# A change to a kernel

A Trainium2 kernel in Tile. Each change is traced through the code before it is run; then its result is given, and at the end why.

## The inputs

From the reference program:

~~~python
D_MODEL = 1024
BATCH = 1
SEQ = 4096
DEPTH = 1
ATTN_WIDTH = D_MODEL // 2
HGRN_WIDTH = D_MODEL - ATTN_WIDTH
MIX_WIDTH = ATTN_WIDTH + HGRN_WIDTH
ATTN_HEAD_DIM = 64
ATTN_HEADS = ATTN_WIDTH // ATTN_HEAD_DIM
HGRN_EXPAND = 128
HGRN_HEADS = HGRN_WIDTH // HGRN_EXPAND
DILATED_PATTERNS = ((128, 1), (512, 4), (2048, 16))
ATTN_BLOCK = 128
ROPE_THETA = 500000.0
ROPE_DIMS = ATTN_HEAD_DIM // 4
HGRN_CHUNK = 64
NORM_EPS = 1e-6
IN_COLS = 4 * ATTN_WIDTH + 4 * HGRN_WIDTH
kernel_name = "hymba_dilated_attn_hgrn2_hybrid"
_first_inputs = setup_inputs
_narrow_inputs = setup_inputs
_drawn_inputs = setup_inputs
def setup_inputs(seed: int = 0) -> dict:
    key = jax.random.key(seed)
    ks = jax.random.split(key, 10)
    x = jax.random.normal(ks[0], (BATCH, SEQ, D_MODEL), jnp.float32)
    offset = jax.random.randint(ks[1], (BATCH, 1), 0, 4096, dtype=jnp.int32)
    positions = (offset + jnp.arange(SEQ, dtype=jnp.int32)[None, :]).astype(jnp.int32)
    w_in = jax.random.normal(ks[2], (DEPTH, D_MODEL, IN_COLS), jnp.float32) * D_MODEL ** -0.5
    w_out = jax.random.normal(ks[3], (DEPTH, MIX_WIDTH, D_MODEL), jnp.float32) * MIX_WIDTH ** -0.5
    mix_norm_w = 1.0 + 0.02 * jax.random.normal(ks[4], (DEPTH, D_MODEL), jnp.float32)
    attn_out_norm_w = 1.0 + 0.02 * jax.random.normal(ks[5], (DEPTH, ATTN_WIDTH), jnp.float32)
    hgrn_out_norm_w = 1.0 + 0.02 * jax.random.normal(ks[6], (DEPTH, HGRN_WIDTH), jnp.float32)
    hgrn_lb_raw = 0.1 * jax.random.normal(ks[7], (DEPTH + 1, HGRN_WIDTH), jnp.float32)
    final_norm_w = 1.0 + 0.02 * jax.random.normal(ks[8], (D_MODEL,), jnp.float32)
    return {"x": x, "positions": positions, "w_in": w_in, "w_out": w_out,
            "mix_norm_w": mix_norm_w, "attn_out_norm_w": attn_out_norm_w,
            "hgrn_out_norm_w": hgrn_out_norm_w, "hgrn_lb_raw": hgrn_lb_raw,
            "final_norm_w": final_norm_w}
def setup_inputs(seed=0):
    import zlib
    import numpy as np
    out = dict(_first_inputs(seed))
    spreads = {}
    factors = {}
    for name, (base, spread) in spreads.items():
        noise = np.random.default_rng([zlib.crc32(name.encode()), seed]).standard_normal(out[name].shape)
        drawn = base * np.exp(spread * noise) if base else spread * noise
        out[name] = __import__('jax').numpy.asarray(drawn.astype(out[name].dtype))
    for name, factor in factors.items():
        out[name] = (out[name] * factor).astype(out[name].dtype)
    return out
def setup_inputs(seed=0):
    out = dict(_narrow_inputs(seed))
    wider = {'mix_norm_w': 3.6,
     'attn_out_norm_w': 8.65,
     'hgrn_out_norm_w': 8.59,
     'hgrn_lb_raw': 12.0,
     'final_norm_w': 3.37}
    for name, times in wider.items():
        mean = out[name].mean()
        out[name] = (mean + times * (out[name] - mean)).astype(out[name].dtype)
    return out
def setup_inputs(seed=0):
    import zlib
    import numpy as np
    out = dict(_drawn_inputs(seed))
    spreads = {}
    factors = {}
    for name, (base, spread) in spreads.items():
        noise = np.random.default_rng([zlib.crc32(name.encode()), seed]).standard_normal(out[name].shape)
        drawn = base * np.exp(spread * noise) if base else spread * noise
        out[name] = __import__('jax').numpy.asarray(drawn.astype(out[name].dtype))
    for name, factor in factors.items():
        out[name] = (out[name] * factor).astype(out[name].dtype)
    return out
~~~

## The kernel

This version passes the check below. Parts that the changes do not touch are left out, as marked.

~~~python
from contextlib import ExitStack
import numpy as np
import concourse.bacc as bacc
import concourse.bass as bass
import concourse.tile as tile
from concourse import mybir
from concourse._compat import with_exitstack
from concourse.bass_utils import run_bass_kernel_spmd
F32 = mybir.dt.float32
F32R = mybir.dt.float32r
I32 = mybir.dt.int32
U8 = mybir.dt.uint8
AF = mybir.ActivationFunctionType
ALU = mybir.AluOpType
AX = mybir.AxisListType
PSUM = bass.MemoryType.PSUM
DRAM = bass.MemoryType.DRAM
S = 4096
D = 1024
NB = 32
KT = 8
NH = 8
EPS = 1e-6
NEG = -1e30
TWO_PI = 6.283185307179586
# ... lines 26 to 28 left out
MAGIC = 12582912.0
BIG = 1.0e19
ORDER = ["A0", "A1", "A2", "A3", "H0", "H1", "H2", "H3"]
def cols(t, r, d, j, n, p=slice(None)):
    return t[p].rearrange("p (g r u) -> p r g u", r=d, u=8)[:, r, 16 * j : 16 * (j + n)]
@with_exitstack
def layer(ctx: ExitStack, tc: tile.TileContext, x, xT, xP, pos, w_in, w_out, nw, anw, hnw, lbraw, fnw,
          ident_in, mask_in, trih_in, invf_in, out):
    nc = tc.nc
    V, A, G, T = nc.vector, nc.scalar, nc.gpsimd, nc.tensor
    dma = nc.sync.dma_start
    const = ctx.enter_context(tc.tile_pool(name="const", bufs=1))
    dram = ctx.enter_context(tc.tile_pool(name="scratch", bufs=1, space=DRAM))
    qk_d = [dram.tile([128, 4, S], F32, name=f"qk_d{p}") for p in range(4)]
    v_d = [dram.tile([S, 2, 128], F32, name=f"v_d{p}") for p in range(4)]
    xh_d = [dram.tile([4, 128, 1024], F32, name=f"xh_d{t}") for t in range(NB // 2)]
    sg_d = dram.tile([S, 512], F32, name="sg_d")
    y_d = dram.tile([S, D], F32, name="y_d")
    ml_d = dram.tile([NH, 2, 2, S], F32, name="ml_d")
    omlb_d = dram.tile([1, 512], F32, name="omlb_d")
    rstd_d = dram.tile([1, S], F32, name="rstd_d")
    ident = const.tile([128, 128], F32, name="ident")
    mask = const.tile([128, 3, 256], F32, name="mask")
    caus = const.tile([128, 128], U8, name="caus")
    nwt = const.tile([128, KT], F32, name="nwt")
    nnwt = const.tile([128, KT], F32, name="nnwt")
    mid = ExitStack()
    wp = mid.enter_context(tc.tile_pool(name="wp", bufs=8))
    xp = mid.enter_context(tc.tile_pool(name="xp", bufs=2))
    one = ExitStack()
    p1p = one.enter_context(tc.tile_pool(name="p1p", bufs=2))
    ssq = p1p.tile([128, NB], F32, name="ssq", bufs=1)
    rstd = p1p.tile([128, NB], F32, name="rstd", bufs=1)
    rcos = p1p.tile([128, NB, 16], F32, name="rcos", bufs=1)
    rsin = p1p.tile([128, NB, 16], F32, name="rsin", bufs=1)
    rstdn = const.tile([128, NB], F32, name="rstdn")
    dma(nwt, nw)
    V.tensor_scalar(nnwt, nwt, -1.0, None, op0=ALU.mult)
    def rotary_tables():
        su = p1p.tile([128, 2, 512], F32, name="C", bufs=3).rearrange("p g c -> p (g c)")
# ... lines 69 to 72 left out
        V.tensor_copy(pf, pt)
        V.tensor_tensor(ang, pf.unsqueeze(2).to_broadcast([128, NB, 8]), inv.unsqueeze(1).to_broadcast([128, NB, 8]),
                        op=ALU.mult)
        V.tensor_scalar(kk, ang, 1.0 / TWO_PI, MAGIC, op0=ALU.mult, op1=ALU.add)
        V.tensor_scalar(kk, kk, MAGIC, None, op0=ALU.subtract)
        for c in (C1, C2, C3):
            V.scalar_tensor_tensor(ang, kk, -c, ang, op0=ALU.mult, op1=ALU.add)
        lim = 3.1415925
        V.tensor_scalar(kk, ang, TWO_PI / 4, None, op0=ALU.add)
        V.tensor_scalar(wrap, kk, TWO_PI / 2, -TWO_PI, op0=ALU.is_gt, op1=ALU.mult)
        V.tensor_tensor(kk, kk, wrap, op=ALU.add)
        for t in (ang, kk):
            V.tensor_scalar(t, t, lim, -lim, op0=ALU.min, op1=ALU.max)
        A.activation(rsin[:, :, 8:16], ang, AF.Sin)
        V.tensor_scalar(rsin[:, :, 0:8], rsin[:, :, 8:16], -1.0, None, op0=ALU.mult)
        for n in range(2):
            A.activation(rcos[:, :, 8 * n : 8 * n + 8], kk, AF.Sin)
    def constants():
        trih = p1p.tile([128, 128], F32, name="trih", tag="gvA", bufs=1)
        for t, src in ((ident, ident_in), (mask, mask_in), (trih, trih_in)):
            dma(t, src)
        V.tensor_scalar(caus, trih, 0.0, None, op0=ALU.is_gt)
    def lower_bounds():
        lb = p1p.tile([4, 2, 128], F32, name="lb", tag="sg")
        mx = p1p.tile([4, 128], F32, name="lbm", bufs=1)
        dma(lb, lbraw.rearrange("t (h e) -> h t e", h=4))
        V.tensor_max(mx, lb[:, 0], lb[:, 1])
        for t in range(2):
            V.tensor_sub(lb[:, t], lb[:, t], mx)
        A.activation(lb, lb, AF.Exp)
        V.tensor_add(mx, lb[:, 0], lb[:, 1])
        V.reciprocal(mx, mx)
        V.tensor_mul(mx, mx, lb[:, 1])
        dma(omlb_d.rearrange("o (h e) -> (o h) e", h=4), mx)
    def rsqrt(pool, u, n, scale, eps, tag):
        m = pool.tile([128, n], F32, name=tag + "m")
        V.tensor_scalar(m, u, scale, eps, op0=ALU.mult, op1=ALU.add)
        r = pool.tile([128, n], F32, name=tag + "r")
        A.activation(r, m, AF.Ln)
        A.activation(r, r, AF.Exp, scale=-0.5)
        q = pool.tile([128, n], F32, name=tag + "q")
        V.tensor_mul(q, r, r)
        V.tensor_mul(q, q, m)
        V.tensor_scalar(q, q, -0.5, 1.5, op0=ALU.mult, op1=ALU.add)
        V.tensor_mul(r, r, q)
        return r
    def after(i, j):
        tc.add_manual_dep(i.ins, j.ins.name, mybir.DependencyInfo(mybir.DependencyClass.NoSync, mybir.DependencyReason.DATA),
                          reason="order of accumulation groups in a bank")
    def fetch_w(g, k, rp, tag, bufs):
        raw = rp.tile([128, 512], F32, name=tag, bufs=bufs)
        dma(raw, w_in[g, k])
        return raw
    def load_w(g, raws=()):
        for k in range(KT):
            raw = raws[k] if k < len(raws) else fetch_w(g, k, xp, "raw", 3)
            hi = wp.tile([128, 512], F32R, name="whi", bufs=8)
            lo = wp.tile([128, 512], F32R, name="wlo", bufs=8)
            for c, s in ((slice(0, 128), nnwt), (slice(128, 512), nwt)):
                A.activation(hi[:, c], raw[:, c], AF.Copy, scale=s[:, k : k + 1])
                V.scalar_tensor_tensor(lo[:, c], raw[:, c], s[:, k : k + 1], hi[:, c].bitcast(F32),
                                       op0=ALU.mult, op1=ALU.subtract)
            yield hi, lo
    def split_tile(src, lo_eng, pool, tag, bufs):
        t = pool.tile([128, 1024], F32R, name=tag, bufs=bufs)
        hi, lo = t[:, 0:512], t[:, 512:1024]
        A.activation(hi, src, AF.Copy)
        lo_eng.tensor_tensor(lo, src, hi.bitcast(F32), op=ALU.subtract)
        return t
    def parts(t):
        return t[:, 0:512], t[:, 512:1024]
    def project(X, W):
        ps = ps_t.tile([128, 512], F32, name="att")
        for k in range(KT):
            hi, lo = X[k // 4]
            c = slice((k % 4) * 128, (k % 4 + 1) * 128)
            whi, wlo = W[k]
            T.matmul(ps, hi[:, c], whi, start=(k == 0), stop=False)
            T.matmul(ps, hi[:, c], wlo, start=False, stop=False)
            T.matmul(ps, lo[:, c], whi, start=False, stop=(k == KT - 1))
        return ps
    def load_pair(t, g):
        res = []
        with tc.high_priority():
            for q in range(4):
                if g == 4:
                    raw = xp.tile([128, 512], F32, name="raw", bufs=3)
                    dma(raw, xP[t, :, q * 512 : (q + 1) * 512])
                    xs = split_tile(raw, G, xp, "xs", 5)
                    dma(xh_d[t][q], xs.bitcast(F32))
                else:
                    xs = xp.tile([128, 1024], F32R, name="xs", bufs=5)
                    dma(xs.bitcast(F32), xh_d[t][q])
                res.append(parts(xs))
        return res
    def accumulate(groups):
        first = None
        for k in range(KT):
            for g, (o, pairs) in enumerate(groups):
                for n, (l, r) in enumerate(pairs(k)):
                    m = T.matmul(o, l, r, start=first is None, stop=(k == KT - 1 and g == len(groups) - 1 and n == 2))
                    if first is None:
                        first = m
                    elif k == 0 and n == 0:
                        after(m, first)
    def project_T(X, W):
        ps = ps_p.tile([128, 512], F32, name="proj")
        def pairs(c):
            def f(k):
                xs = slice(k % 2 * 256, k % 2 * 256 + 256)
                (xh, xl), (wh, wl) = X[k // 2], W[k]
                return (wh[:, c], xh[:, xs]), (wh[:, c], xl[:, xs]), (wl[:, c], xh[:, xs])
            return f
        accumulate([(ps[:, 256 * n : 256 * (n + 1)], pairs(slice(128 * n, 128 * (n + 1)))) for n in range(2)])
        return ps
    def project_N(X, W):
        ps = ps_p.tile([128, 512], F32, name="proj")
        def pairs(n):
            def f(k):
                a = k % 2 * 256 + n * 128
                xs, c = slice(a, a + 128), slice(256, 512)
                (xh, xl), (wh, wl) = X[k // 2], W[k]
                return (xh[:, xs], wh[:, c]), (xh[:, xs], wl[:, c]), (xl[:, xs], wh[:, c])
            return f
        accumulate([(ps[:, 256 * n : 256 * (n + 1)], pairs(n)) for n in range(2)])
        return ps
    def row_stats(t):
        s2 = p1p.tile([128, 2, 2], F32, name="s2")
        for i in range(2):
            for h in range(2):
                xr = xp.tile([128, 512], F32, name="raw", bufs=3)
                dma(xr, x[(2 * t + i) * 128 : (2 * t + i + 1) * 128, h * 512 : (h + 1) * 512])
                A.activation(xr, xr, AF.Square, accum_out=s2[:, i, h : h + 1])
        V.tensor_add(ssq[:, 2 * t : 2 * t + 2], s2[:, :, 0], s2[:, :, 1])
        r = rsqrt(p1p, ssq[:, 2 * t : 2 * t + 2], 2, 1.0 / D, EPS, "rs")
        V.tensor_copy(rstd[:, 2 * t : 2 * t + 2], r)
    def sigm(e):
        V.tensor_scalar(e, e, BIG, 1.0, op0=ALU.min, op1=ALU.add)
        A.activation(e, e, AF.Ln)
        A.activation(e, e, AF.Exp, scale=-1.0)
    def attn_rows(P, b, C, gv):
        bs = slice(b * 128, (b + 1) * 128)
        t2 = p1p.tile([128, 2, 4, 16], F32, name="rot")
        c = C[:, :, 0:256].rearrange("p g (q e) -> p g q e", q=4)
        for n in range(2):
            sn = rsin[:, b : b + 1, 8 * n : 8 * n + 8].unsqueeze(1).to_broadcast([128, 2, 4, 8])
            V.tensor_mul(t2[:, :, :, 8 * n : 8 * n + 8], c[:, :, :, 8 - 8 * n : 16 - 8 * n], sn)
        c16 = c[:, :, :, 0:16]
        V.tensor_mul(c16, c16, rcos[:, b : b + 1, :].unsqueeze(1).to_broadcast([128, 2, 4, 16]))
        V.tensor_add(c16, c16, t2)
        hl = p1p.tile([128, 2, 2, 128], F32R, name="hl")
# ... lines 224 to 228 left out
        pt_ = ps_x.tile([128, 512], F32, name="tr")
        for g in range(2):
            for q in range(2):
                T.transpose(pt_[:, g * 256 + q * 128 : g * 256 + (q + 1) * 128], C[:, g, q * 128 : (q + 1) * 128], ident)
        st = p1p.tile([128, 2, 4, 128], F32R, name="stk")
        p4 = pt_.rearrange("p (g n c) -> p g n c", g=2, n=2)
        A.activation(st[:, :, 0:2], p4, AF.Copy)
        V.tensor_sub(st[:, :, 2:4], p4, st[:, :, 0:2].bitcast(F32))
        for g in range(2):
            dma(qk_d[2 * P + g][:, :, bs], st[:, g].bitcast(F32))
        e = p1p.tile([128, 2, 128], F32, name="sg")
        A.activation(e, C[:, :, 384:512], AF.Exp, scale=-1.0)
        sigm(e)
        V.tensor_mul(e, e, C[:, :, 384:512])
        V.tensor_mul(e, e, gv)
        dma(sg_d[bs, P * 256 : (P + 1) * 256], e.rearrange("p g c -> p (g c)"))
    hst = {}
    def load_vec(pool, p):
        c = slice(p * 128, (p + 1) * 128)
        v0 = pool.tile([128, 128], F32, name="gv0H", bufs=1)
        dma(v0, hnw[:, c].partition_broadcast(128))
        v1 = pool.tile([128, 2], F32, name="gv1", bufs=2)
        dma(v1[:, 0:1], omlb_d[:, c].rearrange("o c -> c o"))
        V.tensor_scalar(v1[:, 1:2], v1[:, 0:1], -1.0, None, op0=ALU.mult)
        return v0, v1
    def hgrn_gates(t, ps):
        omlb, nomlb = hvec[1][:, 0:1], hvec[1][:, 1:2]
        rb = hp.tile([128, 256], F32, name="hrb", bufs=1)
        dma(rb, rstd_d[:, t * 256 : (t + 1) * 256].partition_broadcast(128))
        z = hp.tile([128, 2, 256], F32, name="hz", bufs=1)
        e = hp.tile([128, 2, 256], F32, name="he", bufs=1)
        V.tensor_tensor(z, ps.rearrange("p (a c) -> p a c", a=2), rb.unsqueeze(1).to_broadcast([128, 2, 256]), op=ALU.mult)
        A.activation(e, z, AF.Exp, scale=-1.0)
        sigm(e)
        G.tensor_tensor(z[:, 1], z[:, 1], e[:, 1], op=ALU.mult)
        cum = hp.tile([128, 256], F32, name="hcum", bufs=1)
        A.activation(cum, e[:, 0], AF.Ln, scale=nomlb, bias=1.0)
        V.tensor_tensor_scan(cum, keep, cum, 0.0, op0=ALU.mult, op1=ALU.add)
        c2 = cum.rearrange("p (n c) -> p n c", n=2)
        V.scalar_tensor_tensor(c2, c2[:, :, 127:128].to_broadcast([128, 2, 128]), -0.5, c2, op0=ALU.mult, op1=ALU.add)
        ea = hp.tile([128, 256], F32, name="hea", bufs=2)
        A.activation(ea, cum, AF.Exp)
        A.activation(cum, cum, AF.Exp, scale=-1.0)
        qd = hp.tile([128, 256], F32, name="hqd", bufs=2)
        G.tensor_tensor(qd, z[:, 1], ea, op=ALU.mult)
        kd = hp.tile([128, 256], F32, name="hkd", bufs=2)
        V.scalar_tensor_tensor(kd, e[:, 0], omlb, cum, op0=ALU.mult, op1=ALU.mult)
        return qd, kd, ea
    def hgrn_values(t, ps):
        n0 = 2 * t % 4
        if n0 == 0:
            hst["gv"] = hp.tile([128, 4, 256], F32, name="hgv", bufs=2)
            hst["ss"] = hp.tile([128, 4], F32, name="hss", bufs=2)
        gv = hst["gv"][:, n0 : n0 + 2]
        for n in range(2):
            b = 2 * t + n
            A.activation(gv[:, n], ps[:, 256 * n : 256 * (n + 1)], AF.Copy, scale=rstdn[:, b : b + 1])
        e = hp.tile([128, 2, 128], F32, name="heg", bufs=1)
        A.activation(e, gv[:, :, 0:128], AF.Exp, scale=-1.0)
        sigm(e)
        G.tensor_tensor(gv[:, :, 0:128], gv[:, :, 0:128], e, op=ALU.mult)
        G.tensor_tensor(gv[:, :, 0:128], gv[:, :, 0:128], hvec[0].unsqueeze(1).to_broadcast([128, 2, 128]), op=ALU.mult)
    def hgrn_block(hh, b, qd, kd, g):
        st = hst
        vo = st["gv"][:, b % 4, 128:256]
        p = ps_h.tile([128, 512], F32, name=f"hp{b % 2 + 1}")
        T.transpose(p[:, 0:128], kd, ident)
        k = hp.tile([128, 128], F32, name="hk", bufs=2)
        A.activation(k, p[:, 0:128], AF.Copy)
        T.matmul(p[0:64, 0:128], kd[:, 0:64], qd, start=True, stop=True)
        T.matmul(p[64:128, 64:128], kd[:, 64:128], qd[:, 64:128], start=True, stop=True)
        att = atts[b % 2]
        V.copy_predicated(att, caus, p[:, 0:128])
        kv = T.matmul(p[:, 128:256], k, vo, start=True, stop=True)
        po = p[:, 256:384]
        o1 = T.matmul(po, att, vo, start=True, stop=(b == 0))
        after(o1, kv)
        if b > 0:
            sp = hp.tile([128, 128], F32, name="hs", bufs=2)
            V.tensor_scalar(sp, st["R"], st["g"], g, op0=ALU.mult, op1=ALU.mult)
            T.matmul(po, qd, sp, start=False, stop=True)
        R = hp.tile([128, 128], F32, name="hR", bufs=2)
        if b > 0:
            V.tensor_add(R, p[:, 128:256], sp)
        else:
            V.tensor_copy(R, p[:, 128:256])
        st["R"], st["g"] = R, g
        A.activation(vo, po, AF.Copy)
        A.activation(p[:, 384:512], vo, AF.Square, accum_out=st["ss"][:, b % 4 : b % 4 + 1])
        if b % 4 == 3:
            r = rsqrt(hp, st["ss"], 4, 1.0 / 128, EPS, "hr")
            gv = st["gv"]
            for i in range(4):
                V.scalar_tensor_tensor(gv[:, i, 128:256], gv[:, i, 128:256], r[:, i : i + 1], gv[:, i, 0:128],
                                       op0=ALU.mult, op1=ALU.mult)
            b0 = b - 3
            yv = y_d[b0 * 128 : (b0 + 4) * 128, 512 + hh * 128 : 512 + (hh + 1) * 128].rearrange("(i r u) c -> i u r c", r=16, u=8)
            for i in range(4):
                dma(yv[i], gv[:, i, 128:256])
    def load_qk(h, c0, n):
        cs = slice(c0, c0 + n)
        qk = qk_d[h // 2][64 * (h % 2) : 64 * (h % 2) + 64]
        for t, u0, u1 in ((KH, 1, 1), (KL, 3, 3), (QS, 0, 2)):
            dma(t[0:64, cs].bitcast(F32), qk[:, u0, cs])
            dma(t[64:128, cs].bitcast(F32), qk[:, u1, cs])
    def queries(d, r, j0):
        if d == 1:
            return QS[:, 128 * j0 : 128 * (j0 + 4)]
        q = tp.tile([128, 512], F32R, name="qc", bufs=2)
        if d == 16:
            v = QS.rearrange("p (g r u) -> p r g u", r=16, u=8)[:, r : r + 2]
            G.tensor_copy(q.rearrange("p (r g u) -> p r g u", r=2, u=8), v)
        else:
            G.tensor_copy(q.rearrange("p (g u) -> p g u", u=8), cols(QS, r, d, j0, 4))
        return q
    def score(h, d, r, j0, q, ml, loc):
        ps = ps_t.tile([128, 512], F32, name="att")
        pt = tp.tile([128, 512], F32, name="pt", bufs=5)
        off = 0
        parts = []
        for j in (j0, j0 + 1):
            nk = 2 if j else 1
            o = ps[:, off : off + 128 * nk]
            ks = (r, d, j - nk + 1, nk)
            T.matmul(o, q[:, j % 2 * 128 : (j % 2 + 1) * 128], cols(KH, *ks), start=True, stop=False)
            T.matmul(o, q[:, j % 2 * 128 : (j % 2 + 1) * 128], cols(KL, *ks), start=False, stop=True)
            parts.append((j, nk, o, off))
            off += 128 * nk
        for j, nk, o, off in parts:
            if d == 1:
                m, l = ml[:, 0, j, 2:3], ml[:, 1, j, 2:3]
            else:
                c = j * d + r
                m, l = ml[:, 0, c : c + 1], ml[:, 1, c : c + 1]
            p_ = pt[:, off : off + 128 * nk]
            V.tensor_tensor_reduce(out=p_, in0=o, in1=mask[:, (1, 4, 16).index(d), 256 - 128 * nk : 256], scale=-0.125, scalar=3e38,
                                   op0=ALU.add, op1=ALU.min, accum_out=m)
            A.activation(p_, p_, AF.Exp, scale=-1.0, bias=m, accum_out=l)
            for k in range(nk):
                loc[(j - nk + 1 + k, j)] = pt[:, off + 128 * k : off + 128 * (k + 1)]
    def flip(d, j0, nb, loc):
        units = [(k, q) for k in (j0, j0 + 1) for q in (k, k + 1) if q < nb]
        w = 128 * len(units)
        ps = ps_t.tile([128, 512], F32, name="att")
        for n, u in enumerate(units):
            T.transpose(ps[:, n * 128 : (n + 1) * 128], loc[u], ident)
        ph = tp.tile([128, 512], F32R, name="ph", bufs=4)
        pl = tp.tile([128, 512], F32R, name="pl", bufs=4)
        A.activation(ph[:, :w], ps[:, :w], AF.Copy)
        V.tensor_sub(pl[:, :w], ps[:, :w], ph[:, :w].bitcast(F32))
        return {u: (ph, pl, n * 128) for n, u in enumerate(units)}
    def weigh(seq, out):
        po = ps_o.tile([128, 512], F32, name="po")
        steps = [(v, pp[:, o : o + 128 * n], c, n) for (v, (ph, pl, o), c, n) in seq for pp in (ph, pl)]
        for s, (v, rh, c, n) in enumerate(steps):
            T.matmul(po[:, 128 * c : 128 * (c + n)], v, rh, start=(s == 0), stop=(s == len(steps) - 1))
        return po
    def other(po, o, c=slice(0, 512)):
        t = tp.tile([128, 512], F32, name="pot", bufs=2)
        A.activation(t[o : o + 64, c], po[64 - o : 128 - o, c], AF.Copy)
        return t[o : o + 64, c]
    def exchange(h, di, ml, nat):
        d = (16, 4)[di]
        md = ml_d[h, di]
        ps = ps_t.tile([64, 128], F32, name="att")
        T.transpose(ps, ml.rearrange("i q c -> i (q c)"), ident)
        mt = tp.tile([64, 128], F32, name="mt", tag="mr", bufs=1)
        V.tensor_copy(mt, ps)
        for q in range(2):
            if d == 16:
                mv = md[q].rearrange("(j g r u) -> j r g u", g=16, r=d, u=8)
                for j in range(2):
                    dma(mv[j], mt[32 * q + 16 * j : 32 * q + 16 * (j + 1)].rearrange("r (g u) -> r g u", u=8))
            else:
                mv = md[q].rearrange("(j g r u) -> r j g u", g=16, r=d, u=8)
                for r in range(d):
                    dma(mv[r], mt[32 * q + r : 32 * (q + 1) : d].rearrange("j (g u) -> j g u", u=8))
        mr = tp.tile([32, 2, 128], F32, name="mr", tag="mr", bufs=1)
        dma(mr, md.rearrange("q (b i) -> b q i", i=128))
        return mr
    def arrive(di, mr, nat):
        ps = ps_t.tile([128, 2, 32], F32, name="att")
        for q in range(2):
            T.transpose(ps[:, q], mr[:, q], ident[0:32, 0:32])
        V.tensor_copy(nat[:, :, :, di], ps)
    def head(h):
        p, i = h // 2, h % 2
        nat = tp.tile([128, 2, NB, 3], F32, name="nat", bufs=2)
        pend = []
        for di, d in enumerate((16, 4, 1)):
            nb = NB // d
            sv = v_d[p].rearrange("(j g r u) q c -> r j g u q c", g=16, r=d, u=8)
            ml = nat if d == 1 else tp.tile([128, 2, NB], F32, name="ml", bufs=1)
            loc = {}
            ready = []
            for r in range(d):
                loc[r] = {}
                for j in range(0, nb, 2):
                    ready.append(("s", r, j))
            flips = [(r, j, min(j + 2, nb - 2)) for r in range(d) for j in range(0, nb, 2)]
            fl, carry, grp = {}, None, []
            vh = None
            for n in range(len(ready) + 2):
# ... lines 432 to 438 left out
                while flips and flips[0][0] * (nb // 2) + flips[0][2] // 2 <= done:
                    r, j, _ = flips.pop(0)
                    first = (j % 4 == 0) if d != 16 else (r % 2 == 0)
                    if first:
                        vh = tp.tile([128, 4, 128], F32R, name="vh", bufs=3)
# ... lines 444 to 483 left out
                    if g % 2 == 0:
                        o1 = tp.tile([128, 512], F32, name="o1", bufs=2)
# ... lines 486 to 499 left out
    def finish(h, b0, o1, nat):
        bs = slice(b0 * 128, (b0 + 8) * 128)
        sg = tp.tile([128, 8, 64], F32, name="sgt", bufs=1)
        dma(sg, sg_d[bs, 64 * h : 64 * h + 64].rearrange("(i p) c -> p i c", p=128))
        nm, ls = nat[:, 0, b0 : b0 + 8], nat[:, 1, b0 : b0 + 8]
        top = tp.tile([128, 8], F32, name="top", bufs=1)
        V.tensor_reduce(top, nm, axis=AX.X, op=ALU.min)
        wt = tp.tile([128, 8, 3], F32, name="wt", bufs=1)
        V.tensor_sub(wt, top.unsqueeze(2).to_broadcast([128, 8, 3]), nm)
        A.activation(wt, wt, AF.Exp)
        dw = tp.tile([128, 8, 3], F32, name="dw", bufs=1)
        V.tensor_mul(dw, wt, ls)
        den = tp.tile([128, 8], F32, name="den", bufs=1)
        V.reduce_sum(den, dw, axis=AX.X)
        V.tensor_mul(den, den, den)
        pr = tp.tile([128, 8, 3, 64], F32, name="pr", bufs=1)
        for u in range(4):
            ps = ps_t.tile([128, 2, 3, 64], F32, name="att")
# ... lines 518 to 528 left out
        sq = pr[:, :, 0]
        A.activation(sq, num, AF.Square)
        ss = tp.tile([128, 8], F32, name="nss", bufs=1)
        V.reduce_sum(ss, sq, axis=AX.X)
        V.scalar_tensor_tensor(ss, den, 64 * EPS, ss, op0=ALU.mult, op1=ALU.add)
        r = rsqrt(tp, ss, 8, 1.0 / 64, 0.0, "nr")
        G.tensor_tensor(num, num, r.unsqueeze(2).to_broadcast([128, 8, 64]), op=ALU.mult)
# ... lines 536 to 538 left out
    HEAD_COST = 48 * 2 + 24 + 4 * 4.5
    def attention():
        for c0 in range(0, S, 1024):
            load_qk(0, c0, 1024)
            yield 0.0
        for h in range(NH):
            yield from head(h)
    def take(budget):
        while budget > 0 and queue:
            c = next(queue[0], None)
            if c is None:
                queue.pop(0)
            else:
                budget -= c
        return budget
    psq = ExitStack()
    ps_m = psq.enter_context(tc.tile_pool(name="ps_m", bufs=5, space=PSUM))
    ps_x = psq.enter_context(tc.tile_pool(name="ps_x", bufs=3, space=PSUM))
    w1 = one.enter_context(tc.tile_pool(name="w1", bufs=20))
    def plain_w(P, j):
        res = []
        for k in range(4):
            raw = fetch_w(2 * P, 4 * j + k, xp, "raw", 3)
            hi = wp.tile([128, 512], F32R, name="whi", bufs=8)
            lo = wp.tile([128, 512], F32R, name="wlo", bufs=8)
            s = nwt[:, 4 * j + k : 4 * j + k + 1]
            A.activation(hi, raw, AF.Copy, scale=s)
            V.scalar_tensor_tensor(lo, raw, s, hi.bitcast(F32), op0=ALU.mult, op1=ALU.subtract)
            res.append((hi, lo))
        return res
    def summed_w(P, W):
        W.update({n: [None] * 4 for n in ("T1", "T2", "T3", "T4", "B22")})
        for k in range(4):
            B = []
            for j in range(2):
                tag, shape, bufs, dt = ("stk", [128, 2, 4, 128], 2, F32R) if 2 * k + j in (3, 4) else ("C", [128, 2, 512], 3, F32)
                r = p1p.tile(shape, dt, name=tag, bufs=bufs)
# ... lines 576 to 583 left out
            def unit(name, src):
                W[name][k] = parts(split_tile(src, V, w1, "tw", 20))
            unit("B22", b22)
            V.tensor_tensor(b11, b12, b11, op=ALU.subtract)
            t2 = p1p.tile([128, 512], F32, name="tmp", bufs=2)
# ... lines 589 to 595 left out
    def load_unit(t, then=None):
        a, X = {}, {}
        for i, j in ((0, 0), (1, 0), (1, 1), (0, 1)):
            a[i, j] = p1p.tile([128, 512], F32, name="xr", bufs=5)
            dma(a[i, j], xT[2 * t + i, :, j * 512 : (j + 1) * 512])
        def split(name, src, eng):
            X[name] = parts(split_tile(src, eng, *((p1p, "ss", 3) if name in ("S2", "S3", "S4") else (xp, "xs", 5))))
# ... lines 603 to 605 left out
        s1 = p1p.tile([128, 512], F32, name="tmp", bufs=2)
        G.tensor_tensor(s1, a[1, 1], a[1, 0], op=ALU.add)
        s2 = p1p.tile([128, 512], F32, name="tmp", bufs=2)
# ... lines 609 to 612 left out
        V.tensor_tensor(a[1, 0], a[0, 0], a[1, 0], op=ALU.subtract)
# ... lines 614 to 617 left out
        return X
    def half(ps, X, W, start=True):
        for k in range(4):
            c = slice(k * 128, (k + 1) * 128)
            (hi, lo), (whi, wlo) = X, W[k]
            T.matmul(ps, hi[:, c], whi, start=start and k == 0, stop=False, skip_group_check=not start)
            T.matmul(ps, hi[:, c], wlo, start=False, stop=False, skip_group_check=not start)
            T.matmul(ps, lo[:, c], whi, start=False, stop=(k == 3), skip_group_check=not start)
    def plain_products(t, X, W, C0, third=True):
        pa = ps_m.tile([128, 512], F32, name="m")
        half(pa, X["A11"], W["B11"])
        u2 = p1p.tile([128, 512], F32, name="u2", bufs=2)
        A.activation(u2, pa, AF.Copy)
        pe = None
        if third:
            pe = ps_m.tile([128, 512], F32, name="m")
            half(pe, X["S4"], W["B22"])
        half(pa, X["A12"], W["B21"], start=False)
        A.activation(C0[:, 0], pa, AF.Copy, scale=rstd[:, 2 * t : 2 * t + 1])
        return u2, pe
    def unit_rows(P, t, X, W, gv, C0, begun):
        u2, pe = begun
        b0, b1 = 2 * t, 2 * t + 1
        C1 = p1p.tile([128, 2, 512], F32, name="C", bufs=3)
        if pe is None:
            pe = ps_m.tile([128, 512], F32, name="m")
            half(pe, X["S4"], W["B22"])
        pb = ps_m.tile([128, 512], F32, name="m")
        half(pb, X["S2"], W["T2"])
        V.tensor_tensor(u2, pb, u2, op=ALU.add)
        pc = ps_m.tile([128, 512], F32, name="m")
        half(pc, X["S1"], W["T1"])
        u4 = p1p.tile([128, 512], F32, name="u4", bufs=1)
        V.tensor_tensor(u4, pc, u2, op=ALU.add)
        V.tensor_tensor(C0[:, 1], pe, u4, op=ALU.add)
        A.activation(C0[:, 1], C0[:, 1], AF.Copy, scale=rstd[:, b0 : b0 + 1])
        pd = ps_m.tile([128, 512], F32, name="m")
        half(pd, X["S3"], W["T3"])
        V.tensor_tensor(C1[:, 1], pd, u4, op=ALU.add)
        half(pd, X["A22"], W["T4"], start=False)
        V.tensor_tensor(C1[:, 0], pd, u2, op=ALU.add)
        A.activation(C1, C1, AF.Copy, scale=rstd[:, b1 : b1 + 1])
        attn_rows(P, b0, C0, gv)
        attn_rows(P, b1, C1, gv)
    def row_tile():
        return p1p.tile([128, 2, 512], F32, name="C", bufs=3)
    rotary_tables()
    W = {"B11": plain_w(0, 0)}
    def tables_done():
        tc.strict_bb_all_engine_barrier()
        A.preload_act_table_set("natural_log_exp_and_others")
    X = load_unit(0, tables_done)
# ... lines 670 to 672 left out
    for P in range(2):
        if P:
            W = {"B11": plain_w(1, 0), "B21": plain_w(1, 1)}
            summed_w(1, W)
        gv = p1p.tile([128, 2, 128], F32, name="gvA", bufs=1)
        dma(gv, anw[:, P * 256 : (P + 1) * 256].rearrange("o (g c) -> o g c", g=2).partition_broadcast(128))
        early = None
        for t in range(NB // 2):
            if not P and t != 1:
                row_stats(t)
            if early:
                C0, begun = early
                early = None
            else:
                C0 = row_tile()
                begun = plain_products(t, X, W, C0)
            Xn = load_unit((t + 1) % (NB // 2)) if (P, t) != (1, NB // 2 - 1) else None
            if (P, t) == (0, 0):
                row_stats(1)
                C0n = row_tile()
                early = C0n, plain_products(1, Xn, W, C0n, third=False)
            unit_rows(P, t, X, W, gv, C0, begun)
            X = Xn
            if (P, t) == (0, 3):
                lower_bounds()
            if (P, t) == (1, 2):
                pr_ = ps_x.tile([128, 512], F32, name="tr")
                T.transpose(pr_[0:32, 0:128], rstd, ident)
                rr = p1p.tile([32, 128], F32, name="rr", bufs=1)
                V.tensor_copy(rr.rearrange("b (u r) -> b r u", r=16), pr_[0:32, 0:128].rearrange("b (r u) -> b r u", u=8))
                T.transpose(pr_[:, 128:160], rr, ident[0:32, 0:32])
                V.tensor_copy(rstdn, pr_[:, 128:160])
                dma(rstd_d.rearrange("o (b p) -> (o b) p", p=128), rr)
    one.close()
    psq.close()
    ps_p = ctx.enter_context(tc.tile_pool(name="ps_p", bufs=1, space=PSUM))
    ps_t = ctx.enter_context(tc.tile_pool(name="ps_t", bufs=4, space=PSUM))
    ps_o = ctx.enter_context(tc.tile_pool(name="ps_o", bufs=1, space=PSUM))
    ps_h = ctx.enter_context(tc.tile_pool(name="ps_h", bufs=1, space=PSUM))
    two = ExitStack()
    big = two.enter_context(tc.tile_pool(name="big", bufs=1))
    tp = two.enter_context(tc.tile_pool(name="tp", bufs=2))
    QS = big.tile([128, S], F32R, name="QS")
    KH = big.tile([128, S], F32R, name="KH")
    KL = big.tile([128, S], F32R, name="KL")
    OA = big.tile([128, S], F32, name="OA")
    queue = [attention()]
    rate = NH * HEAD_COST / (4 * NB - 20)
    left = 0.0
    three = ExitStack()
    hp = three.enter_context(tc.tile_pool(name="hp", bufs=1))
    atts = []
    for i in range(2):
        t = hp.tile([128, 128], F32, name=f"att{i}", bufs=1)
        V.memset(t, 0.0)
        atts.append(t)
    keep = hp.tile([128, 256], F32, name="keep", bufs=1)
    V.memset(keep, 1.0)
    V.memset(keep[:, 0:256:128], 0.0)
    X = load_pair(0, 4)
    W = list(load_w(4))
    for _ in range(4):
        next(queue[0])
    for g in range(4, 8):
        hvec = load_vec(hp, g - 4)
        for t in range(NB // 2):
            qd, kd, ea = hgrn_gates(t, project_T(X, W))
            hgrn_values(t, project_N(X, W))
            if (g, t) != (7, NB // 2 - 1):
                X = load_pair((t + 1) % (NB // 2), g + (t + 1) // (NB // 2))
            for n in range(2):
                c = slice(128 * n, 128 * (n + 1))
                hgrn_block(g - 4, 2 * t + n, qd[:, c], kd[:, c], ea[:, 128 * n + 127 : 128 * n + 128])
                left = take(left + rate)
        if g < 7:
            W = list(load_w(g + 1))
    def fetch_wo(n, k, rp, tag, bufs):
        raw = rp.tile([128, 512], F32, name=tag, bufs=bufs)
        dma(raw, w_out[k * 128 : (k + 1) * 128, n * 512 : (n + 1) * 512])
        return raw
    def split_wo(raw, hi, lo):
        A.activation(hi, raw, AF.Copy)
        V.tensor_sub(lo, raw, hi.bitcast(F32))
        return hi, lo
    def load_y(b):
        res = []
        for hf in range(2):
            yt = xp.tile([128, 512], F32, name="raw", bufs=3)
            dma(yt, y_d[b * 128 : (b + 1) * 128, hf * 512 : (hf + 1) * 512])
            pt_ = ps_h.tile([128, 512], F32, name=f"hp{hf + 1}")
            for k in range(4):
                c = slice(k * 128, (k + 1) * 128)
                T.transpose(pt_[:, c], yt[:, c], ident)
            res.append(parts(split_tile(pt_, V, xp, "xs", 5)))
        return res
    WO = [[], []]
    for k in range(KT):
        raw = fetch_wo(0, k, xp, "raw", 3)
        WO[0].append(split_wo(raw, wp.tile([128, 512], F32R, name="whi", bufs=8), wp.tile([128, 512], F32R, name="wlo", bufs=8)))
    three.close()
    fp = two.enter_context(tc.tile_pool(name="fp", bufs=2))
    raws = [fetch_wo(1, k, fp, "woraw", 4) for k in range(4)]
    fnwt = fp.tile([128, D], F32, name="fnwt", bufs=1)
    dma(fnwt, fnw.partition_broadcast(128))
    take(10 ** 9)
    Y = [load_y(0), load_y(1)]
    ps0 = [project(Y[0], WO[0]), project(Y[1], WO[0])]
    w1hi = big.tile([128, S], F32R, name="w1hi", tag="QS")
    w1lo = big.tile([128, S], F32R, name="w1lo", tag="KH")
    xr4 = big.tile([128, S], F32, name="xr4", tag="KL")
    for k in range(KT):
        raw = raws[k] if k < 4 else fetch_wo(1, k, fp, "woraw", 4)
        c = slice(k * 512, (k + 1) * 512)
        WO[1].append(split_wo(raw, w1hi[:, c], w1lo[:, c]))
    xrs = {}
    def residual(b, n, ps):
        if b not in xrs:
            xrs[b] = xr4[:, b % 4 * D : (b % 4 + 1) * D]
            dma(xrs[b], x[b * 128 : (b + 1) * 128, :])
        cn = slice(n * 512, (n + 1) * 512)
        V.tensor_add(xrs[b][:, cn], ps, xrs[b][:, cn])
    def final_norm(b):
        xr = xrs.pop(b)
        ss = fp.tile([128, 2], F32, name="fss")
        for n in range(2):
            sq = fp.tile([128, 512], F32, name="fsq")
            A.activation(sq, xr[:, n * 512 : (n + 1) * 512], AF.Square, accum_out=ss[:, n : n + 1])
        V.tensor_add(ss[:, 0:1], ss[:, 0:1], ss[:, 1:2])
        r = rsqrt(fp, ss[:, 0:1], 1, 1.0 / D, EPS, "fr")
        V.scalar_tensor_tensor(xr, xr, r, fnwt, op0=ALU.mult, op1=ALU.mult)
        dma(out[b * 128 : (b + 1) * 128, :].rearrange("(u r) c -> r u c", r=16), xr)
    for b in range(2):
# ... lines 805 to 809 left out
    for b in range(2, NB):
        Yb, Yn = Yn, load_y(b + 1) if b + 1 < NB else None
        for n in range(2):
            residual(b, n, project(Yb, WO[n]))
# ... lines 814 to 816 left out
def kernel(x, positions, w_in, w_out, mix_norm_w, attn_out_norm_w, hgrn_out_norm_w, hgrn_lb_raw, final_norm_w):
# ... lines 818 to 822 left out
    for name in ORDER:
        p = int(name[1])
        if name[0] == "A":
            for t in range(4):
                idx.append(np.arange(128) + 512 * t + 128 * p)
        else:
            for t in (1, 0, 3, 2):
                idx.append(np.arange(128) + 2048 + 512 * t + 128 * p)
    idx = np.concatenate(idx)
    w = np.ascontiguousarray(w_in[0][:, idx].reshape(KT, 128, 8, 512).transpose(2, 0, 1, 3))
    i = np.arange(128)
    ms = []
    for m in (16, 4, 1):
        n = m * (i // (8 * m) * 8 + i % 8) + i // 8 % m
        for lower in (False, True):
            ms.append(np.where((n[:, None] >= n[None, :]) if lower else (n[:, None] <= n[None, :]), 0.0, NEG).astype(f))
    arrays = {
        "x": xc,
# ... lines 841 to 851 left out
        "mask_in": np.concatenate(ms, axis=1).reshape(128, 3, 256),
        "trih_in": ((i[:, None] <= i[None, :]) - 0.5).astype(f),
        "invf_in": np.tile((f(500000.0) ** (-np.arange(8, dtype=f) * f(0.125))).astype(f), (128, 1)),
    }
    nc = bacc.Bacc("TRN2", target_bir_lowering=False, num_devices=1)
    args = [nc.dram_tensor(n, a.shape, mybir.dt.from_np(a.dtype), kind="ExternalInput").ap() for n, a in arrays.items()]
    o = nc.dram_tensor("out", (S, D), F32, kind="ExternalOutput").ap()
    with tile.TileContext(nc, schedule_with_timeline_sim=True) as tc:
        layer(tc, *args, o)
    r = run_bass_kernel_spmd(nc, [arrays], core_ids=[0])
    return r.results[0]["out"].reshape(1, S, D)
~~~

## The check

Each version is built for the chip and then run in the instruction-level simulator with its race detector on. The run must end, and the outputs must be finite and agree with the reference within bounds. A version can fail by a data race, a semaphore race, a deadlock, NaN or inf, wrong values, a read of memory that it has not written, or a refusal by the build. The simulator fills memory that was never written with NaN and refuses most reads of bytes that still belong to an earlier tile. Tile gives a tile its slot at its first write; tiles of one tag take their slots in the order in which the code first writes them, while other ready work may be reordered; a deadlock over slots is found when the kernel is built.

## Change 1, to the kernel above

~~~diff
--- before.py
+++ after.py
@@ -49,7 +49,7 @@
     rstd_d = dram.tile([1, S], F32, name="rstd_d")
     ident = const.tile([128, 128], F32, name="ident")
     mask = const.tile([128, 3, 256], F32, name="mask")
-    caus = const.tile([128, 128], U8, name="caus")
+    caus = const.tile([128, 256], U8, name="caus")
     nwt = const.tile([128, KT], F32, name="nwt")
     nnwt = const.tile([128, KT], F32, name="nnwt")
     mid = ExitStack()
@@ -91,7 +91,8 @@
         trih = p1p.tile([128, 128], F32, name="trih", tag="gvA", bufs=1)
         for t, src in ((ident, ident_in), (mask, mask_in), (trih, trih_in)):
             dma(t, src)
-        V.tensor_scalar(caus, trih, 0.0, None, op0=ALU.is_gt)
+        for n in range(2):
+            V.tensor_scalar(caus[:, 128 * n : 128 * (n + 1)], trih, 0.0, None, op0=ALU.is_gt)
     def lower_bounds():
         lb = p1p.tile([4, 2, 128], F32, name="lb", tag="sg")
         mx = p1p.tile([4, 128], F32, name="lbm", bufs=1)
@@ -288,40 +289,55 @@
         sigm(e)
         G.tensor_tensor(gv[:, :, 0:128], gv[:, :, 0:128], e, op=ALU.mult)
         G.tensor_tensor(gv[:, :, 0:128], gv[:, :, 0:128], hvec[0].unsqueeze(1).to_broadcast([128, 2, 128]), op=ALU.mult)
-    def hgrn_block(hh, b, qd, kd, g):
-        st = hst
-        vo = st["gv"][:, b % 4, 128:256]
-        p = ps_h.tile([128, 512], F32, name=f"hp{b % 2 + 1}")
-        T.transpose(p[:, 0:128], kd, ident)
-        k = hp.tile([128, 128], F32, name="hk", bufs=2)
-        A.activation(k, p[:, 0:128], AF.Copy)
-        T.matmul(p[0:64, 0:128], kd[:, 0:64], qd, start=True, stop=True)
-        T.matmul(p[64:128, 64:128], kd[:, 64:128], qd[:, 64:128], start=True, stop=True)
-        att = atts[b % 2]
-        V.copy_predicated(att, caus, p[:, 0:128])
-        kv = T.matmul(p[:, 128:256], k, vo, start=True, stop=True)
-        po = p[:, 256:384]
-        o1 = T.matmul(po, att, vo, start=True, stop=(b == 0))
-        after(o1, kv)
-        if b > 0:
-            sp = hp.tile([128, 128], F32, name="hs", bufs=2)
-            V.tensor_scalar(sp, st["R"], st["g"], g, op0=ALU.mult, op1=ALU.mult)
-            T.matmul(po, qd, sp, start=False, stop=True)
-        R = hp.tile([128, 128], F32, name="hR", bufs=2)
-        if b > 0:
-            V.tensor_add(R, p[:, 128:256], sp)
-        else:
-            V.tensor_copy(R, p[:, 128:256])
-        st["R"], st["g"] = R, g
-        A.activation(vo, po, AF.Copy)
-        A.activation(p[:, 384:512], vo, AF.Square, accum_out=st["ss"][:, b % 4 : b % 4 + 1])
-        if b % 4 == 3:
+    def hgrn_pair(hh, t, qd, kd, ea):
+        st, n0 = hst, 2 * t % 4
+        p = ps_h.tile([128, 512], F32, name="hp1")
+        both = [slice(128 * n, 128 * (n + 1)) for n in range(2)]
+        vo = [st["gv"][:, n0 + n, 128:256] for n in range(2)]
+        for c in both:
+            T.transpose(p[:, c], kd[:, c], ident)
+        k = hp.tile([128, 256], F32, name="hk", bufs=1)
+        A.activation(k, p[:, 0:256], AF.Copy)
+        for c in both:
+            T.matmul(p[0:64, c], kd[:, c.start : c.start + 64], qd[:, c], start=True, stop=True)
+        for c in both:
+            T.matmul(p[64:128, c.start + 64 : c.stop], kd[:, c.start + 64 : c.stop], qd[:, c.start + 64 : c.stop],
+                     start=True, stop=True)
+        att = atts[t % 2]
+        V.copy_predicated(att, caus, p[:, 0:256])
+        last = None
+        for n, c in enumerate(both):
+            last = T.matmul(p[:, 256 + 128 * n : 384 + 128 * n], k[:, c], vo[n], start=True, stop=True)
+        for n, c in enumerate(both):
+            b = 2 * t + n
+            if b:
+                sp = hp.tile([128, 128], F32, name="hs", bufs=2)
+                V.tensor_scalar(sp, st["R"], st["g"], None, op0=ALU.mult)
+            m = T.matmul(p[:, c], att[:, c], vo[n], start=True, stop=(b == 0))
+            after(m, last)
+            last = m
+            if b:
+                last = T.matmul(p[:, c], qd[:, c], sp, start=False, stop=True)
+                after(last, m)
+            R = hp.tile([128, 128], F32, name="hR", bufs=2)
+            kv = p[:, 256 + 128 * n : 384 + 128 * n]
+            if b:
+                V.tensor_add(R, kv, sp)
+            else:
+                V.tensor_copy(R, kv)
+            st["R"], st["g"] = R, ea[:, c.stop - 1 : c.stop]
+        vo2 = st["gv"][:, n0 : n0 + 2, 128:256]
+        A.activation(vo2, p[:, 0:256].rearrange("p (n c) -> p n c", n=2), AF.Copy)
+        sq = hp.tile([128, 128], F32, name="hsq", bufs=1)
+        for n in range(2):
+            A.activation(sq, vo[n], AF.Square, accum_out=st["ss"][:, n0 + n : n0 + n + 1])
+        if n0 == 2:
             r = rsqrt(hp, st["ss"], 4, 1.0 / 128, EPS, "hr")
             gv = st["gv"]
             for i in range(4):
                 V.scalar_tensor_tensor(gv[:, i, 128:256], gv[:, i, 128:256], r[:, i : i + 1], gv[:, i, 0:128],
                                        op0=ALU.mult, op1=ALU.mult)
-            b0 = b - 3
+            b0 = 2 * t - 2
             yv = y_d[b0 * 128 : (b0 + 4) * 128, 512 + hh * 128 : 512 + (hh + 1) * 128].rearrange("(i r u) c -> i u r c", r=16, u=8)
             for i in range(4):
                 dma(yv[i], gv[:, i, 128:256])
@@ -705,7 +721,7 @@
                 dma(rstd_d.rearrange("o (b p) -> (o b) p", p=128), rr)
     one.close()
     psq.close()
-    ps_p = ctx.enter_context(tc.tile_pool(name="ps_p", bufs=1, space=PSUM))
+    ps_p = ctx.enter_context(tc.tile_pool(name="ps_p", bufs=2, space=PSUM))
     ps_t = ctx.enter_context(tc.tile_pool(name="ps_t", bufs=4, space=PSUM))
     ps_o = ctx.enter_context(tc.tile_pool(name="ps_o", bufs=1, space=PSUM))
     ps_h = ctx.enter_context(tc.tile_pool(name="ps_h", bufs=1, space=PSUM))
@@ -723,7 +739,7 @@
     hp = three.enter_context(tc.tile_pool(name="hp", bufs=1))
     atts = []
     for i in range(2):
-        t = hp.tile([128, 128], F32, name=f"att{i}", bufs=1)
+        t = hp.tile([128, 256], F32, name=f"att{i}", bufs=1)
         V.memset(t, 0.0)
         atts.append(t)
     keep = hp.tile([128, 256], F32, name="keep", bufs=1)
@@ -740,10 +756,9 @@
             hgrn_values(t, project_N(X, W))
             if (g, t) != (7, NB // 2 - 1):
                 X = load_pair((t + 1) % (NB // 2), g + (t + 1) // (NB // 2))
-            for n in range(2):
-                c = slice(128 * n, 128 * (n + 1))
-                hgrn_block(g - 4, 2 * t + n, qd[:, c], kd[:, c], ea[:, 128 * n + 127 : 128 * n + 128])
-                left = take(left + rate)
+            left = take(left + rate)
+            hgrn_pair(g - 4, t, qd, kd, ea)
+            left = take(left + rate)
         if g < 7:
             W = list(load_w(g + 1))
     def fetch_wo(n, k, rp, tag, bufs):
@@ -759,7 +774,7 @@
         for hf in range(2):
             yt = xp.tile([128, 512], F32, name="raw", bufs=3)
             dma(yt, y_d[b * 128 : (b + 1) * 128, hf * 512 : (hf + 1) * 512])
-            pt_ = ps_h.tile([128, 512], F32, name=f"hp{hf + 1}")
+            pt_ = ps_p.tile([128, 512], F32, name="proj")
             for k in range(4):
                 c = slice(k * 128, (k + 1) * 128)
                 T.transpose(pt_[:, c], yt[:, c], ident)
~~~

### Trace

1. The diff, hunk by hunk.
   - `caus` grows from [128, 128] to [128, 256] U8.
   - `constants` fills both halves of `caus` from `trih`.
   - `hgrn_block` becomes `hgrn_pair`: two blocks share one bank, tag `hp1`. `hk` becomes 256 wide with bufs=1, tag `hsq` is new, and the state lines for `sp`, `R`, `st["g"]` are rewritten.
   - `ps_p` goes from bufs 1 to 2.
   - `atts` tiles become 256 wide.
   - The call site makes one call per `t`, with a `take` before and after it.
   - `load_y` uses tag `proj` of `ps_p` instead of `hp1`/`hp2`.

2. Bank count. Before: `proj` 1, `att` 4, `po` 1, `hp1` and `hp2` 2, total 8. After: `proj` 2, `att` 4, `po` 1, `hp1` 1, total 8. The Trainium skill gives 8 banks of 2 KiB per partition, and [128, 512] F32 fills one. This fits.

3. SBUF. `atts` gains 2 x 512 B, `hsq` 512 B, `caus` 128 B; `hk` stays at 1024 B (2 x 512 against 1 x 1024). The growth is 1664 B per partition. The total cannot be formed because tile lines are omitted, so no finding rests on it.

4. Mask. Does `V.copy_predicated(att, caus, p[:, 0:256])` have matching shapes and written bytes? `att`, `caus` and the PSUM slice are all [128, 256]. `caus` columns 0:128 and 128:256 are written in `constants`. Each half selects row s <= column t. For block 0, rows 0:64 columns 0:128 come from the first score matmul and rows 64:128 columns 64:128 from the second; block 1 is the same shifted by 128. Rows 64:128, columns 0:64 still hold transposed `kd`, but there s > t, so the predicate is zero and `att` keeps its memset zero. One PSUM operand and two SBUF ones, all starting at partition 0. Legal.

5. Accumulation groups. Could a `start` clear the bits of an open group? For a middle trip, t=5, blocks 10 and 11: the two kv matmuls are closed single groups in columns 256:384 and 384:512. Then `m` for block 10 starts columns 0:128 and is ordered after the second kv by `after(m, last)`. Its second matmul carries `start=False` and `after(last, m)`. Block 11's `m` is ordered after that matmul, so its clear comes only when block 10 is finished. Cleared bits leave data intact, by the Trainium skill's PSUM page, so kv stays readable. At t=0 block 0 has one closed matmul and block 1 has two. The order holds.

6. Reuse of columns. The output overwrites columns 0:256, which held the scores. `copy_predicated` reads them first, and `m` reads the `att` it wrote, so the order is a true dependence. `k` is copied out before the score matmuls overwrite the transposes, by tracked write-after-read. The V reads of kv between PE writes in one bank are serialised by Tile's bank tracking. No unordered access is found.

7. Slots. `hs` has 2 slots and each `sp` is last read by `R` of the same block. `hR` has 2: `R` of block b reads `sp`, and `st["R"]` of b-1 is read by `sp` before a third is written. `hea` has 2: at t+1, n=0 reads `ea` from t, and both slots are live without a third. `hk` with one slot is released by the kv matmuls, which wait on nothing later. The single `hp1` is released by the `vo2` copy and the reads of kv. No cycle among these appears.

8. Tail. `load_y` writes `proj`, four transposes into columns 0:512, then `split_tile` reads 512 columns. Two slots rotate, and `project` uses `att`. This closes.

9. State decay. Does the new `sp` equal the old one? Old: `V.tensor_scalar(sp, st["R"], st["g"], g, op0=ALU.mult, op1=ALU.mult)`, thus R_prev * g_prev * g_now. New: `V.tensor_scalar(sp, st["R"], st["g"], None, op0=ALU.mult)`, thus R_prev * g_prev. The factor g_now is gone. It could be absorbed elsewhere, so the gates are traced next.

10. `hgrn_gates` is not in the diff. With L the block's last cumulative log gate, `cum` becomes cum - L/2, `ea` is exp(cum - L/2), and its column 127 is g = exp(L/2). `qd` is q * exp(cum - L/2), and `kd` carries exp(-(cum - L/2)). The state after a block is S = g * R, so R_prev * g_prev is S_prev. The true carry-in output is q * exp(cum) * S_prev = `qd` * g_now * S_prev. The new code forms `qd` * S_prev, too large by exp(-L/2) per channel. The carry in R is wrong too: S = g * (kv + g * S_prev) is needed, but g * (kv + S_prev) is formed. Nothing restores the factor.

11. Size of the error. `cum` sums Ln(1 - omlb * e) over 128 rows, e a sigmoid of a roughly unit normal projection. `hgrn_lb_raw` has spread 0.1 * 12 = 1.2, so the difference of its two rows has about 1.7, and omlb is its sigmoid. A typical channel, omlb 0.5: about -0.29 per row, L near -38, error factor e^19. With 128 channels per head the largest omlb is near 0.98: about -0.77 per row, L near -98, factor e^49, about 2e21. S_prev is of order 1 there, because the last rows of the previous block contribute undecayed.

12. What follows numerically. At block 1 the first rows of `qd` have this factor in such channels, so `po` reaches around 1e20 or more, finite in fp32. `A.activation(sq, vo[n], AF.Square, accum_out=...)` squares it: 1e40 exceeds 3.4e38, giving inf in `sq` and `hss`. By plain arithmetic, if nothing stopped the run at the inf, m in `rsqrt` would be inf, Ln would give inf, Exp with scale -0.5 would give 0, then `V.tensor_mul(q, q, m)` would be 0 * inf = NaN. r would be NaN and multiply `gv` into `y_d`, then the out projection. In the old code the same product has g_now, which cancels the growth to exp(cum) <= 1.

13. Would only finite error be possible? If no channel reached L below about -87, the squares would stay finite; if the run then went on to its end, row norm would hide the size but not the direction, giving wrong values. With 512 channels, roughly one in twenty-five having omlb above 0.95 (L near -88 or lower), and 31 later blocks per head, overflow is much the likelier.

14. Forecast: the banks, slots, groups and mask hold. The lost g_now is certain on every schedule. It is expected to overflow in the square; finite wrong values are the second possibility.

Verdict before the run: it produces NaN or inf (chance of passing: 2 in 100).

### Result

The version was refused by the build.

~~~text
ValueError: Not enough space for pool "hp" with 28.21875 kb per partition, max_allocated=0 in MemoryType.SB. There was 26.6875 kb per partition left
  Pool allocated at kernel.py:739
  line 875, in kernel: layer(tc, *args, o)
~~~

## Trying a fix

Pool `hp` asks 28.21875 kb, 28896 B, and 26.6875 kb, 27328 B, are left: 1568 B short. Its printed tiles, small ones padded to 32 B, add up to exactly 28896. The wider `att` tiles add 1024 B and the `sq` line's tag `hsq` 512 B; `caus` takes 128 B outside. The overrun is set off by those three growths. At least 1568 B must go. `hsq` can go back to PSUM, over kv that `R` has read (512 B); `k` can take tag `heg`, whose tile is dead by then (1024 B). That is 32 B too few, so `hs` drops to one slot (512 B). These keep the paired layout. Behind the refusal stands step 9's fault: `sp` lacks this block's gate, which is restored too.

~~~diff
--- before.py
+++ after.py
@@ -297,5 +297,5 @@
         for c in both:
             T.transpose(p[:, c], kd[:, c], ident)
-        k = hp.tile([128, 256], F32, name="hk", bufs=1)
+        k = hp.tile([128, 256], F32, name="hk", tag="heg", bufs=1)
         A.activation(k, p[:, 0:256], AF.Copy)
         for c in both:
@@ -312,6 +312,6 @@
             b = 2 * t + n
             if b:
-                sp = hp.tile([128, 128], F32, name="hs", bufs=2)
-                V.tensor_scalar(sp, st["R"], st["g"], None, op0=ALU.mult)
+                sp = hp.tile([128, 128], F32, name="hs", bufs=1)
+                V.tensor_scalar(sp, st["R"], st["g"], ea[:, c.stop - 1 : c.stop], op0=ALU.mult, op1=ALU.mult)
             m = T.matmul(p[:, c], att[:, c], vo[n], start=True, stop=(b == 0))
             after(m, last)
@@ -329,7 +329,6 @@
         vo2 = st["gv"][:, n0 : n0 + 2, 128:256]
         A.activation(vo2, p[:, 0:256].rearrange("p (n c) -> p n c", n=2), AF.Copy)
-        sq = hp.tile([128, 128], F32, name="hsq", bufs=1)
         for n in range(2):
-            A.activation(sq, vo[n], AF.Square, accum_out=st["ss"][:, n0 + n : n0 + n + 1])
+            A.activation(p[:, 256 + 128 * n : 384 + 128 * n], vo[n], AF.Square, accum_out=st["ss"][:, n0 + n : n0 + n + 1])
         if n0 == 2:
             r = rsqrt(hp, st["ss"], 4, 1.0 / 128, EPS, "hr")
~~~

The pool falls by 2048 B to 26848 B, 480 B under the limit. Each reused slot waits only for instructions earlier in program order: `heg` before `k`, one `sp` after the last one's matmul and add, so no cycle over slots appears. The squares follow the reads of kv in `R`. The restored gate gives the old recurrence. What remains is an unseen fault of the paired bank that the refusal hid, such as a reordered group; this seems unlikely. Chance of passing: 84 in 100.

The patched version passed the check.

The run confirms that `hp` fits at 26848 B and that the shared tags, the single `hs` slot and the restored gate pass together. No hunk was tested alone, and the patched version was not run on a chip. The patch cures the shortage for the check. It gives up overlap: the next `heg` waits for the kv matmuls, the next `sp` for the last one's readers, and `hp1` is held until the squares end.

## Why change 1 failed

The rule that decides the case comes from the message: when the kernel is built, a pool's bytes per partition must fit in what the pools open with it leave. Before the change `hp` took 27,360 B of 27,456 B, so only 96 B of slack protected these lines. Either `att` growth or the new `hsq` alone exceeds that slack, and so does the wider `caus`.

On a chip. The build refuses this version, so no program exists and nothing reaches a chip.

The trace in hindsight. Step 3 went wrong: "The total cannot be formed because tile lines are omitted". It counted the 1,664 B growth correctly, then rested no finding on it.

A lower bound was enough. With 32 B rounding, the printed tiles give `big` 65,536, `wp` 32,768, `xp` 26,624, `const` 4,032 and `tp` 56,544, or 185,504 B. Adding `hp` makes 214,400 B. The Trainium skill's SBUF page leaves about 208 KiB, 212,992 B. Omitted lines can only add to the sum.

Step 14 repeated the error by ranking a numeric fault first, although a build refusal precedes any value. The lost factor of steps 9 and 10 is real in the code, and the patched version multiplies by `ea[:, c.stop - 1 : c.stop]` again. No run executed the version without it, so the overflow and NaN of step 12 remain untested.

To carry over. When a change widens tiles or adds a tag in SBUF pools that are open together, sum the printed tiles of all those pools as a lower bound against about 208 KiB per partition. Omitted lines do not excuse skipping that sum, and growth of 1.5 KiB can be enough to overflow.
